# A change to a kernel

A Trainium2 kernel in raw Bass. Each change is traced through the code before it is run; then its result is given, and at the end why.

## The inputs

From the reference program:

~~~python
D_MODEL = 1024
BATCH = 1
SEQ = 256
DEPTH = 2
N_CONV_LAYERS = DEPTH // 2
N_MLA_LAYERS = DEPTH - N_CONV_LAYERS
CONV_WIDTH = 3
V_HEAD_DIM = 128
N_HEADS = D_MODEL // V_HEAD_DIM
QK_NOPE_DIM = 128
QK_ROPE_DIM = 64
KV_LORA_RANK = D_MODEL // 4
Q_LORA_RANK = 3 * D_MODEL // 8
D_FF = -(-8 * D_MODEL // (3 * 256)) * 256
ROPE_THETA = 10000.0
RMS_EPS = 1e-6
Q_BLOCK = 128
DEPTH_2 = 1
CHUNK = 64
LEFT_CHUNKS = 8
A_HEADS = 8
A_HEAD_DIM = 64
A_WIDTH = A_HEADS * A_HEAD_DIM
REL_CLIP = 128
B_HEADS = 4
B_HEAD_DIM = 128
B_WIDTH = B_HEADS * B_HEAD_DIM
CONV_K = 4
PEER_HEADS = 8
N_KEYS = 128
N_EXPERTS = N_KEYS * N_KEYS
PEER_TOPK = 16
D_KEY = 256
PEER_BLOCK = 128
EPS = 1e-6
IN_SIZES = [A_WIDTH, A_WIDTH, A_WIDTH, 2 * B_WIDTH, B_WIDTH, B_WIDTH, B_HEADS, B_HEADS, D_MODEL, D_MODEL]
IN_COLS = sum(IN_SIZES)
_drawn_inputs = setup_inputs
def setup_inputs(seed=0):
    out = dict(first_inputs(seed))
    for name, value in second_inputs(seed + 1).items():
        if name != "x":
            out[name + "_2"] = value
    return out
def setup_inputs(seed=0):
    import zlib
    import numpy as np
    out = dict(_drawn_inputs(seed))
    spreads = {}
    factors = {'conv_ffn_norm_g': 5.12,
     'kv_norm_g': 8.0,
     'kv_latent_norm_g': 8.0,
     'mla_norm_g': 8.0,
     'mla_q_norm_g': 8.0,
     'mla_ffn_norm_g': 5.635,
     'b_ada_2': 3.042,
     'norm1_g_2': 8.0,
     'conv_b_2': 200.0,
     'b_igate_2': 64.0,
     'rel_bias_2': 8.0,
     'mlstm_norm_g_2': 29.341,
     'norm2_g_2': 21.28,
     'final_g_2': 21.281}
    for name, (base, spread) in spreads.items():
        noise = np.random.default_rng([zlib.crc32(name.encode()), seed]).standard_normal(out[name].shape)
        drawn = base * np.exp(spread * noise) if base else spread * noise
        out[name] = __import__('jax').numpy.asarray(drawn.astype(out[name].dtype))
    for name, factor in factors.items():
        out[name] = (out[name] * factor).astype(out[name].dtype)
    return out
~~~

## The kernel

This version passes the check below. Parts that the changes do not touch are left out, as marked.

~~~python
from contextlib import ExitStack
import numpy as np
import concourse.bass as bass
from concourse import mybir
ALU = mybir.AluOpType
ACT = mybir.ActivationFunctionType
F32 = mybir.dt.float32
F32R = mybir.dt.float32r
U32 = mybir.dt.uint32
I32 = mybir.dt.int32
AX = mybir.AxisListType.X
P = 128
T = 256
TB = T // P
D = 1024
DC = D // P
FF = 2816
FT = FF // P
HEADS = 8
NOPE, ROPE = 128, 64
# ... lines 21 to 35 left out
RING = 3
LEAD = 2
STAGES = [("conv_in", 3 * DC), ("conv_out", DC), ("ffn1", 3 * FT), ("latent", 7), ("uq", 6), ("ukv", 4),
          ("attn_out", DC), ("ffn2", 3 * FT), ("proj", 45), ("branch", DC), ("mix_out", DC),
          ("peer_q", 2 * PH), ("peer", 2 * NK)]
FIRST = {}
BLOCKS = 0
for _name, _count in STAGES:
    FIRST[_name] = BLOCKS
    BLOCKS += _count
NORMS = [("conv", DC, 1), ("ffn1", DC, 1), ("mla", DC, 2), ("qlat", QC, 1), ("kvlat", KC, 1), ("ffn2", DC, 1),
         ("final", DC, 0), ("mix", DC, 1), ("peer", DC, 1), ("final2", DC, 0)]
NORM_NO = {n: i for i, (n, _, _) in enumerate(NORMS)}
GAIN = {}
GAINS = 0
for _name, _count in [("conv", DC), ("ffn1", DC), ("kv", DC), ("mla", DC), ("kvlat", KC), ("qlat", QC), ("ffn2", DC),
                      ("final", DC), ("norm1", DC), ("norm2", DC), ("final2", DC), ("mlstm", BH), ("c", DC),
                      ("b_ada", 6 * DC), ("conv_w", CW * DC), ("conv2_w", CK * 2 * BH), ("conv2_b", 2 * BH),
                      ("inv_freq", 1)]:
    GAIN[_name] = GAINS
    GAINS += _count
def block_no(const, trip=None, per_trip=1):
    return (const, trip, per_trip)
def number(block):
    const, trip, per_trip = block
    return const if trip is None else const + trip * (RING * per_trip)
def lap(block):
    const, trip, per_trip = block
    return const // RING if trip is None else const // RING + trip * per_trip
def after(block, k):
    return (block[0] + k,) + block[1:]
def wait(eng, sem, value):
    if isinstance(value, int) and value <= 0:
        return
    eng.wait_ge(sem, value)
# ... lines 71 to 77 left out
for _name, _count in [("ident", P), ("iota", P), ("ones", P), ("mask", 3 * P), ("upto", P), ("past0", P + 1),
# ... lines 79 to 81 left out
def build(nc, stream, ada, gains, consts, positions, x_in, band_bias, gate_bias, sub_keys, out, put_off):
    with ExitStack() as ctx:
        place = [(nc.sbuf_base + 63) // 64 * 64]
        def sem(name):
            return ctx.enter_context(nc.semaphore(name))
        def sb(name, shape, dt=F32):
            t = nc.alloc_sbuf_tensor_at(name, shape, dt, offset=place[0])
            place[0] += (int(np.prod(shape[1:])) * 4 + 31) // 32 * 32
            assert place[0] <= nc.sbuf_usable_end, (name, place[0])
            return t
# ... lines 92 to 97 left out
        gv = sb("gv", [P, GAINS])
        mod = sb("mod", [P, 6 * DC])
# ... lines 100 to 103 left out
        csilu = sb("csilu", [P, DC])
# ... lines 105 to 117 left out
        place[0] = max(arena, peer_at + 8 * P * 4 * 2)
        gates = sb("gates", [P, T, NK])
        place[0] = arena
        yh = sb("yh", [P, DC, T], F32R)
        yl = sb("yl", [P, DC, T], F32R)
# ... lines 123 to 129 stand in the diff
        pr = sb("pr", [P, 2, T])
        pt = sb("pt", [P, 2, 3 * P])
        stat = sb("stat", [P, 4, 2 * AH])
        place[0] = shared
# ... lines 134 to 146 left out
        qn = sb("qn", [P, HEADS, T])
        qpe = sb("qpe", [P, 2, 2, T])
        kn = sb("kn", [P, HEADS, T])
        vm = sb("vm", [P, TB, HEADS, NOPE])
# ... lines 151 to 190 left out
        wk = ctx.enter_context(nc.psum_tensor("wk", [P, 4, 512], F32))
# ... lines 192 to 203 left out
        summed = sem("summed")
        rooted = sem("rooted")
# ... lines 206 to 227 left out
        turned = sem("turned")
        pt_ready = sem("pt_ready")
        mixed = sem("mixed")
        mixed_hi = sem("mixed_hi")
# ... lines 232 to 238 stand in the diff
        mod_ready = sem("mod_ready")
        proj_dve = sem("proj_dve")
        proj_act = sem("proj_act")
        sigmoids = sem("sigmoids")
# ... lines 243 to 285 left out
        def const(name):
            a, b = CONST[name]
            return cst[:, a:b]
        def gain(name, k=0):
            return gv[:, GAIN[name] + k:GAIN[name] + k + 1]
# ... lines 291 to 296 left out
        added = {name: i * DC for i, name in enumerate(["conv_out", "ffn1", "attn_out", "ffn2", "mix_out", "peer"])}
        def attention_base(kind):
            return 0 if kind == "latent" else HEADS
# ... lines 300 to 302 left out
        def _(sp):
            for half in range(2):
                sp.dma_start(h[:, half * 4:half * 4 + 4], x_in[:, half * 4:half * 4 + 4]).then_inc(x_landed[half], 16)
            for n in range(RING):
                sp.dma_start(raw[:, n], stream[n]).then_inc(raw_in[n], 16)
            with sp.Fori(1, BLOCKS // RING) as i:
# ... lines 309 to 314 left out
                sp.dma_start(raw[:, n % RING], stream[n]).then_inc(raw_in[n % RING], 16)
            sp.wait_ge(scaled, scaled_before("final2") + DC)
            sp.dma_start(out, sq[:]).then_inc(out_sent, 16)
            sp.wait_ge(out_sent, 16)
# ... lines 319 to 349 stand in the diff
            p0 = FIRST["peer"]
            pool.wait_ge(lo_ready, p0 + LEAD)
            with pool.Fori(0, EARLY // RING) as t:
                for k in range(RING):
# ... lines 354 to 359 left out
            with pool.Fori(0, EARLY // RING - 1) as t:
# ... lines 361 to 365 left out
        def _(pe):
# ... lines 367 to 374 left out
            def features(blk, bank, ah, al, first_wait=None):
                ready(blk)
                for c in range(DC):
                    if first_wait is not None:
                        pe.wait_ge(normed, first_wait + c + 1)
                    mm = three(wk[:, bank, 0:T], piece(wh, blk, c * P, c * P + P), piece(wl, blk, c * P, c * P + P),
                               ah[:, c], al[:, c], c == 0, c == DC - 1)
                mm.then_inc(block_used, 1)
            def tokens(blk, bank, ah, al, n, first_wait=None):
                ready(blk)
                for c in range(DC):
                    if first_wait is not None:
                        pe.wait_ge(normed, first_wait + c + 1)
                    for b in range(TB):
                        mm = three(wk[:, bank, b * P:b * P + n], ah[:, c, b * P:(b + 1) * P], al[:, c, b * P:(b + 1) * P],
                                   piece(wh, blk, c * P, c * P + n), piece(wl, blk, c * P, c * P + n),
                                   c == 0 and b == 0, c == DC - 1, skip=True)
                mm.then_inc(block_used, 1)
# ... lines 393 to 400 stand in the diff
                if c == n - 1:
                    mm.then_inc(summed, 1)
            def norm_sums(name, first=0):
                for c in range(first, NORMS[NORM_NO[name]][1]):
# ... lines 405 to 407 left out
            def conv_tile(c, blk, first):
                wait(pe, gate_copied, c)
                features(blk, 0, xh, xl, normed_before("conv") if first else None)
                wait(pe, gated, c)
                features(after(blk, 1), 1, xh, xl)
                wait(pe, conved, c)
                features(after(blk, 2), 2, xh, xl)
            conv_tile(0, block_no(0), True)
            with pe.Fori(1, DC) as c:
                conv_tile(c, block_no(0, c), False)
            def add_out(stage, ah, al, done, count, norm):
                for c in range(DC):
                    blk = block_no(FIRST[stage] + c)
                    if c == 0:
                        pe.wait_ge(done, count)
                    wait(pe, res_add, added[stage] + c - 2 if c >= RING else 0)
                    features(blk, blk[0] % RING, ah, al)
                    if c >= 2:
# ... lines 426 to 431 stand in the diff
                def w2(blk, j, start, stop):
                    ready(blk)
                    pe.wait_ge(hid_lo, base + j + 1)
                    for o in range(DC):
                        mm = three(acc_tile(o), piece(wh, blk, o * P, o * P + P), piece(wl, blk, o * P, o * P + P),
                                   hidh[:], hidl[:], start and o % 2 == 0, stop, skip=True)
                    mm.then_inc(block_used, 1)
                b0 = first % RING
                features(block_no(first), b0, xh, xl, normed_before(norm))
                features(block_no(first + 1), (b0 + 1) % RING, xh, xl)
                def triple(j, blk, start):
                    pe.wait_ge(silu_ready, base + j)
                    features(blk, b0, xh, xl)
                    pe.wait_ge(hid_ready, base + j)
                    features(after(blk, 1), (b0 + 1) % RING, xh, xl)
                    w2(after(blk, 2), j - 1, start, False)
                triple(1, block_no(first + 2), True)
                with pe.Fori(2, FT) as j:
                    triple(j, block_no(first - 1, j), False)
                w2(block_no(first + 3 * FT - 1), FT - 1, False, True)
            ffn("ffn1", "ffn1", 0)
            norm_sums("mla")
            base = normed_before("mla")
            for k in range(7):
                blk = block_no(FIRST["latent"] + k)
                wait(pe, lat_read, k - 2)
# ... lines 458 to 467 left out
            for k in range(6):
                blk = block_no(FIRST["uq"] + k)
                wait(pe, uq_read, k - 2)
                ready(blk)
                for t in range(2):
                    for c in range(QC):
                        at = (t * QC + c) * P
                        mm = three(wk[:, k % RING, t * T:(t + 1) * T], piece(wh, blk, at, at + P), piece(wl, blk, at, at + P),
# ... lines 476 to 481 left out
            for k in range(4):
                blk = block_no(FIRST["ukv"] + k)
                wait(pe, ukv_read, k - 1)
                ready(blk)
                b = 2 * (k % 2)
                if k < 2:
                    for t in range(4):
                        for c in range(KC):
                            at = c * 512 + t * P
                            mm = three(wk[:, b + t // 2, (t % 2) * T:(t % 2 + 1) * T], piece(wh, blk, at, at + P),
                                       piece(wl, blk, at, at + P), lath[:, c], latl[:, c], c == 0, c == KC - 1)
                else:
                    for t in range(TB):
                        for c in range(KC):
                            mm = three(wk[:, b + t], lath[:, c, t * P:(t + 1) * P], latl[:, c, t * P:(t + 1) * P],
# ... lines 497 to 503 stand in the diff
                        pe.wait_ge(masked, TB * (h0 + i))
                        r = AHD * (i % 2)
                        for b in range(TB):
                            mm = pe.matmul(wk[:, 3, b * P:b * P + (b + 1) * P], qa[r:r + AHD, i // 2, b * P:(b + 1) * P],
# ... lines 508 to 510 left out
                    for b in range(TB):
                        n = (b + 1) * P
                        unit = TB * (h0 + i) + b
                        wait(pe, masked, unit - 2)
                        bank = wk[:, unit % 3, 0:n]
# ... lines 516 to 521 left out
                def turn(i):
                    n = h0 + i
                    wait(pe, pt_ready, n - 1)
                    for b in range(TB):
                        pe.wait_ge(probs, TB * n + b + 1)
                        for k in range(b + 1):
                            at = (b + k) * P
                            mm = pe.transpose(acc[:, n % 2, at:at + P], pr[:, b, k * P:(k + 1) * P], const("ident"))
                    mm.then_inc(turned, 1)
                def mix(i):
                    n = h0 + i
                    pe.wait_ge(pt_ready, n + 1)
                    if kind == "latent":
                        wait(pe, mixed_lo, i - 1)
# ... lines 536 to 539 left out
                    else:
                        r = AHD * (i % 2)
                        bank = 2 + (i // 2) % 2
                        wait(pe, mixed_lo, HEADS + i // 2 - 1 if i >= 4 else 0)
# ... lines 544 to 549 left out
                for i in range(HEADS):
                    if kind == "band":
                        beside(i, 0)
                    if i + 1 < HEADS:
                        scores(i + 1)
# ... lines 555 to 578 stand in the diff
            def proj(k):
                blk = block_no(FIRST["proj"] + k)
                bank = blk[0] % RING
                if k == 0:
                    tokens(blk, bank, xh, xl, 2 * BH, base)
                elif 9 <= k < 17:
# ... lines 585 to 590 left out
                    for b in range(TB):
                        for c in range(2):
                            mm = three(wk[:, b], xh[:, 2 * s + c, b * P:(b + 1) * P], xl[:, 2 * s + c, b * P:(b + 1) * P],
# ... lines 594 to 607 left out
            def m_scores(unit):
                i, b = divmod(unit, TB)
                n = (b + 1) * P
                pe.wait_ge(decays, i + 1)
                if b == 0:
                    pe.matmul(acc[:, 0, 0:P + 1], const("upto"), rr[:, 0, 0:P + 1], start=True, stop=True)
                else:
                    pe.matmul(acc[:, 0, 0:T + 1], const("upto"), rr[:, 1], start=True, stop=False, skip_group_check=True)
                    pe.matmul(acc[:, 0, 0:P + 1], const("ones"), rr[:, 0, 0:P + 1], start=False, stop=True,
# ... lines 617 to 620 left out
            for unit in range(TB * BH):
                i, b = divmod(unit, TB)
                proj(13 + 2 * unit)
                pe.wait_ge(weighted, unit + 1)
                for k in range(b + 1):
                    mm = pe.transpose(acc[:, 2, k * P:(k + 1) * P], sv[:, k * P:(k + 1) * P], const("ident"))
# ... lines 627 to 633 left out
                wait(pe, m_out, unit)
# ... lines 635 to 639 left out
            for i in range(BH):
                wait(pe, m_gated, i - 1)
                for b in range(TB):
                    mm = pe.transpose(acc[:, i % 2, b * P:(b + 1) * P], hb[:, b, i], const("ident"))
                mm.then_inc(m_turned, 1)
            pe.wait_ge(m_gated, BH)
            def two_more(i, half):
                if 30 + 2 * i + half < 45:
                    proj(30 + 2 * i + half)
            attention("band", two_more)
            pe.wait_ge(mixed_lo, HEADS + AH // 2)
            pe.wait_ge(m_lo, BH)
            pe.wait_ge(proj_act, 30)
            for k in range(DC):
                blk = block_no(FIRST["branch"] + k)
                ready(blk)
                wait(pe, branch_sum, k - 1)
                for s in range(2):
                    for c in range(4):
                        at = (4 * s + c) * P
                        mm = three(wk[:, 2 * (k % 2) + s, 0:T], piece(wh, blk, at, at + P), piece(wl, blk, at, at + P),
                                   yh[:, 4 * s + c], yl[:, 4 * s + c], c == 0, c == 3)
                mm.then_inc(block_used, 1)
            add_out("mix_out", xh, xl, branch_lo, DC, "peer")
            base = normed_before("peer")
            for k in range(2 * PH):
                blk = block_no(FIRST["peer_q"] + k)
                wait(pe, qp_ready, k - 2)
# ... lines 668 to 670 left out
            for n in range(4 * TB):
                b, g = divmod(n, 4)
                wait(pe, key_read, n - 3)
# ... lines 674 to 677 left out
            p0 = FIRST["peer"]
# ... lines 679 to 684 left out
            with pe.Fori(1, EARLY_CHOICE // RING - 1) as t:
                for k in range(RING):
                    early(t * RING + k, k, block_no(p0 + k, t))
            for i in range(EARLY_CHOICE - RING, EARLY_CHOICE):
                if i == EARLY_CHOICE - 1:
                    pe.wait_ge(keys_ready, TB)
                    pe.wait_ge(key_read, 4 * TB)
                    for b in range(TB):
                        for s in range(3):
                            mm = pe.transpose(acc[:, b, s * P:(s + 1) * P], key[:, b, s].rearrange("p h k -> p (h k)"),
                                              const("ident"))
# ... lines 696 to 748 left out
        def _(sc_e):
            def hi(blk):
                n = number(blk)
                sc_e.wait_ge(raw_in[blk[0] % RING], (lap(blk) + 1) * 16)
                wait(sc_e, block_used, n - (RING - 1))
# ... lines 754 to 760 left out
            def square(name, c, src, src_sem=None, src_base=0):
                if c == 0:
                    wait(sc_e, normed, normed_before(name))
# ... lines 764 to 766 left out
            def norm(name, src, src_sem=None, src_base=0, splits=(), first=0):
                n = NORMS[NORM_NO[name]][1]
                sc0 = scaled_before(name)
                nc.scalar.preload_act_table(ACT.Sqrt)
                for c in range(first, n):
                    square(name, c, src, src_sem, src_base)
                sc_e.wait_ge(summed, NORM_NO[name] + 1)
                nc.scalar.activation(sd[:], wk[:, 3, 0:T], ACT.Sqrt, bias=cols[:, 0:1], scale=1.0 / (n * P)
                                     ).then_inc(rooted, 1)
                for s, (dst, off, b) in enumerate(splits):
                    for c in range(n):
                        sc_e.wait_ge(scaled, sc0 + s * n + c + 1)
                        if b is None:
                            ins = nc.scalar.activation(dst[:, off + c], sq[:, c], ACT.Copy)
                        else:
                            ins = nc.scalar.activation(dst[:, off + c], sq[:, c], ACT.Identity,
                                                       bias=mod[:, b * DC + c:b * DC + c + 1])
                        ins.then_inc(normed_hi, 1)
            sc_e.dma_start(gv[:], gains).then_inc(const_in, 16)
# ... lines 786 to 795 left out
            nc.scalar.activation(csilu[:], gv[:, GAIN["c"]:GAIN["c"] + DC], ACT.Silu).then_inc(csilu_ready, 1)
# ... lines 797 to 799 left out
            def conv_tile(c, blk):
                ahead(blk)
                used(blk)
                wait(sc_e, gated, c)
                nc.scalar.activation(gc[:], wk[:, 0, 0:T], ACT.Copy).then_inc(gate_copied, 1)
# ... lines 805 to 807 left out
                dst = yh[:, c] if isinstance(c, int) else yh[:, bass.ds(c, 1)].rearrange("p a t -> p (a t)")
                nc.scalar.activation(dst, cv[:, 2], ACT.Copy).then_inc(conved_hi, 1)
# ... lines 810 to 812 left out
            def add_out(stage, norm_name):
                for c in range(DC):
                    ahead(block_no(FIRST[stage] + c))
                    if c >= 1:
                        square(norm_name, c - 1, h, res_add, added[stage])
            add_out("conv_out", "ffn1")
            def ffn(stage, norm_name, turn, res):
                first = FIRST[stage]
                base = turn * FT
                b0 = first % RING
                norm(norm_name, h, res_add, res, splits=[(xh, 0, None)], first=DC - 1)
                def silu(blk, j):
                    used(blk)
                    wait(sc_e, hid_ready, base + j)
                    nc.scalar.activation(sg[:], wk[:, b0, 0:T], ACT.Silu).then_inc(silu_ready, 1)
                def split_hid(j, used_before):
                    sc_e.wait_ge(hid_ready, base + j + 1)
                    sc_e.wait_ge(block_used, used_before)
                    nc.scalar.activation(hidh[:], hid[:], ACT.Copy).then_inc(hid_hi, 1)
                ahead(block_no(first))
                silu(block_no(first), 0)
                ahead(block_no(first + 1))
                def triple(j, blk):
                    ahead(blk)
                    split_hid(j - 1, number(blk))
                    silu(blk, j)
                    ahead(after(blk, 1))
                    ahead(after(blk, 2))
                triple(1, block_no(first + 2))
                with sc_e.Fori(2, FT) as j:
                    triple(j, block_no(first - 1, j))
                last = block_no(first + 3 * FT - 1)
                split_hid(FT - 1, number(last))
                ahead(last)
# ... lines 847 to 857 left out
            def attention(kind, beside=None):
                h0 = attention_base(kind)
                def exps(i):
                    for b in range(TB):
                        sc_e.wait_ge(masked, TB * (h0 + i) + b + 1)
                        wait(sc_e, turned, h0 + i)
                        nc.scalar.activation(pr[:, b, 0:(b + 1) * P], sc[:, b, 0:(b + 1) * P], ACT.Exp,
                                             bias=stat[:, 0, TB * i + b:TB * i + b + 1],
                                             accum_out=stat[:, 1, TB * i + b:TB * i + b + 1]).then_inc(expd, 1)
                def keep_hi(j):
                    if kind == "latent":
                        sc_e.wait_ge(mixed, j + 1)
                        nc.scalar.activation(yh[:, j], acc[:, 2 + j % 2, 0:T], ACT.Copy).then_inc(mixed_hi, 1)
                    elif j % 2 == 1:
                        sc_e.wait_ge(mixed, h0 + j + 1)
                        nc.scalar.activation(yh[:, j // 2], acc[:, 2 + (j // 2) % 2, 0:T], ACT.Copy).then_inc(mixed_hi, 1)
                exps(0)
                for i in range(HEADS):
                    if beside:
                        beside(i, 0)
                    n = h0 + i
                    sc_e.wait_ge(turned, n + 1)
                    wait(sc_e, mixed, n - 1)
                    nc.scalar.activation(pt[:, n % 2], acc[:, n % 2, 0:3 * P], ACT.Copy).then_inc(pt_ready, 1)
                    if i + 1 < HEADS:
                        exps(i + 1)
                    if beside:
                        beside(i, 1)
                    if i >= 1:
                        keep_hi(i - 1)
                keep_hi(HEADS - 1)
# ... lines 889 to 893 left out
            def proj(k):
# ... lines 895 to 903 left out
                if k in (12, 16):
                    dst = vb[:].rearrange("p b h d -> p b (h d)") if k == 12 else va[:].rearrange("p b h d -> p b (h d)")
                    nc.scalar.activation(dst, wk[:, 0:2], ACT.Copy).then_inc(proj_act, 1)
                elif k < 25:
                    dst = qa[:, k - 17] if k < 21 else ka[:, k - 21]
                    nc.scalar.activation(dst, src, ACT.Copy).then_inc(proj_act, 1)
                else:
                    dst = ob[:, k - 25] if k < 29 else (ga if k < 37 else gb)[:, (k - 29) % DC]
                    nc.scalar.activation(dst, src, ACT.Tanh, scale=0.5).then_inc(proj_act, 1)
                    sc_e.wait_ge(proj_act, k - 14)
                    nc.scalar.activation(dst, dst, ACT.Copy, scale=0.5, bias=0.5).then_inc(sigmoids, 1)
# ... lines 915 to 929 left out
            for unit in range(TB * BH):
# ... lines 931 to 934 left out
                wait(sc_e, m_mixed, unit)
# ... lines 936 to 955 left out
            for k in range(2 * PH):
# ... lines 957 to 959 left out
                nc.scalar.activation(qp[:, k], wk[:, blk[0] % RING, 0:T], ACT.Copy).then_inc(qp_ready, 1)
# ... lines 961 to 966 left out
            def activate(blk, i, k):
                used(blk)
                nc.scalar.activation(acts[:, k], wk[:, k, 0:T], ACT.Gelu_apprx_tanh).then_inc(act_ready, 1)
# ... lines 970 to 1028 left out
            def later(blk, i, k):
# ... lines 1030 to 1032 left out
                nc.scalar.activation(acts[:, k], wk[:, k, 0:T], ACT.Gelu_apprx_tanh).then_inc(act_ready, 1)
# ... lines 1034 to 1042 left out
            with sc_e.Fori(0, (NK - 2 - EARLY) // RING - 1) as t:
# ... lines 1044 to 1049 left out
            norm("final2", h, res_add, 5 * DC)
        @block.vector
        def _(dve):
            v = nc.vector
            done = [0]
            def chain(ins):
                done[0] += 1
                ins.then_inc(step, 1)
                dve.wait_ge(step, done[0])
# ... lines 1059 to 1068 left out
            def norm(name, src, splits=(), dst=None):
                n = NORMS[NORM_NO[name]][1]
                sc0, hi0 = scaled_before(name), normed_before(name)
                dve.wait_ge(rooted, NORM_NO[name] + 1)
                wait(dve, scaled, sc0)
                wait(dve, normed, hi0)
                chain(v.reciprocal(rs[:], sd[:]))
                def scale(g, c, to):
                    v.scalar_tensor_tensor(out=to, in0=src[:, c], scalar=g(c), in1=rs[:], op0=ALU.mult,
                                           op1=ALU.mult).then_inc(scaled, 1)
                if dst is not None:
                    for c in range(n):
                        scale(dst[0], c, dst[1][:, c])
                    return
                for s, (g, th, tl, off, shift) in enumerate(splits):
                    def rest(c):
                        dve.wait_ge(normed_hi, hi0 + s * n + c + 1)
                        a, b = sq[:, c], th[:, off + c].bitcast(F32)
                        if shift is None:
                            ins = v.tensor_tensor(tl[:, off + c], a, b, ALU.subtract)
                        else:
                            ins = v.scalar_tensor_tensor(out=tl[:, off + c], in0=a, in1=b, op0=ALU.add, op1=ALU.subtract,
                                                         scalar=mod[:, shift * DC + c:shift * DC + c + 1])
                        ins.then_inc(normed, 1)
                    for c in range(n):
                        if s > 0:
                            dve.wait_ge(normed, hi0 + (s - 1) * n + c + 1)
                        scale(g, c, sq[:, c])
                        if c >= 1:
                            rest(c - 1)
                    rest(n - 1)
            def gain_of(name):
                return lambda c: gain(name, c)
# ... lines 1102 to 1112 left out
            norm("conv", h, splits=[(gain_of("conv"), xh, xl, 0, None)])
            chain(v.tensor_copy(ang[:, 0], pos_i[:]))
            chain(v.tensor_scalar(ang[:, 1], ang[:, 0], gain("inv_freq"), None, ALU.mult))
            chain(v.tensor_scalar(ang[:, 2], ang[:, 1], float(1 / (2 * np.pi)), ROUND, ALU.mult, ALU.add))
            chain(v.tensor_scalar(ang[:, 2], ang[:, 2], -ROUND, None, ALU.add))
            for k, part in enumerate(TWO_PI_PARTS):
                chain(v.scalar_tensor_tensor(out=ang[:, 1], in0=ang[:, 2], scalar=-part, in1=ang[:, 1],
                                             op0=ALU.mult, op1=ALU.add))
# ... lines 1121 to 1123 left out
            def conv_tile(c, blk):
# ... lines 1125 to 1127 left out
                w0 = GAIN["conv_w"]
                taps = gv[:, w0:w0 + CW * DC]
# ... lines 1130 to 1133 left out
                wait(dve, conv_step, c * CW)
                wait(dve, conved_lo, c)
                v.tensor_tensor(z[:, CW - 1:], gc[:], wk[:, 1, 0:T], ALU.mult).then_inc(gated, 1)
# ... lines 1137 to 1140 left out
                v.scalar_tensor_tensor(out=cv[:, 1], in0=z[:, 1:T + 1], scalar=at(taps, 1, CW), in1=cv[:, 0],
                                       op0=ALU.mult, op1=ALU.add).then_inc(conv_step, 1)
                dve.wait_ge(conv_step, c * CW + 2)
                v.scalar_tensor_tensor(out=cv[:, 0], in0=z[:, 2:T + 2], scalar=at(taps, 2, CW), in1=cv[:, 1],
                                       op0=ALU.mult, op1=ALU.add).then_inc(conv_step, 1)
# ... lines 1146 to 1148 left out
                v.tensor_tensor(cv[:, 2], cv[:, 0], wk[:, 2, 0:T], ALU.mult).then_inc(conved, 1)
                dve.wait_ge(conved_hi, c + 1)
                tile = (lambda t: t[:, c]) if isinstance(c, int) else \
                    (lambda t: t[:, bass.ds(c, 1)].rearrange("p a t -> p (a t)"))
                v.tensor_tensor(tile(yl), cv[:, 2], tile(yh).bitcast(F32), ALU.subtract).then_inc(conved_lo, 1)
# ... lines 1154 to 1163 stand in the diff
                        ins = v.tensor_tensor(h[:, c], h[:, c], src, ALU.add)
                    else:
                        ins = v.scalar_tensor_tensor(out=h[:, c], in0=src, scalar=factor(c), in1=h[:, c], op0=ALU.mult,
# ... lines 1167 to 1173 stand in the diff
                norm(norm_name, h, splits=[(gain_of(norm_name), xh, xl, 0, None)])
                def product(blk, j):
                    used(blk)
                    dve.wait_ge(silu_ready, base + j + 1)
                    wait(dve, hid_lo, base + j)
                    v.tensor_tensor(hid[:], sg[:], wk[:, (b0 + 1) % RING, 0:T], ALU.mult).then_inc(hid_ready, 1)
                def rest(j):
                    dve.wait_ge(hid_hi, base + j + 1)
                    v.tensor_tensor(hidl[:], hid[:], hidh[:].bitcast(F32), ALU.subtract).then_inc(hid_lo, 1)
                ahead(block_no(first))
                ahead(block_no(first + 1))
                product(block_no(first + 1), 0)
                def triple(j, blk):
                    ahead(blk)
                    rest(j - 1)
# ... lines 1189 to 1204 stand in the diff
                blk = block_no(FIRST["latent"] + k)
                ahead(blk)
                used(blk)
                b = blk[0] % RING
                if k < 2:
                    v.tensor_copy(lat[:, k], wk[:, b, 0:T]).then_inc(lat_read, 1)
                elif k == 3:
                    x1, x2 = wk[:, (b - 1) % RING, 0:T], wk[:, b, 0:T]
# ... lines 1213 to 1219 left out
                    v.tensor_tensor(kpe[:, 1], rt[:, 1, T:2 * T], rt[:, 0, T:2 * T], ALU.add).then_inc(lat_read, 1)
                elif k > 3:
                    v.tensor_copy(lat[:, KC + k - 4], wk[:, b, 0:T]).then_inc(lat_read, 1)
            norm("qlat", lat[:, KC:], splits=[(gain_of("qlat"), lath, latl, KC, None)])
            for k in range(6):
                blk = block_no(FIRST["uq"] + k)
                ahead(blk)
                if k == 0:
                    norm("kvlat", lat, splits=[(gain_of("kvlat"), lath, latl, 0, None)])
                used(blk)
                b = k % RING
                if k < 4:
                    v.tensor_copy(qn[:, 2 * k:2 * k + 2], wk[:, b].rearrange("p (a t) -> p a t", a=2)).then_inc(uq_read, 1)
                elif k == 5:
                    x1 = wk[:, (b - 1) % RING].rearrange("p (a t) -> p a t", a=2)
                    x2 = wk[:, b].rearrange("p (a t) -> p a t", a=2)
                    dve.wait_ge(lat_read, 7)
                    for s in range(2):
# ... lines 1238 to 1245 left out
                        ins = v.tensor_tensor(qpe[:, 1, s], rt[:, 1, T:2 * T], rt[:, 0, T:2 * T], ALU.add)
                        chain(ins)
                    v.engine_nop().then_inc(uq_read, 2)
            for k in range(4):
                blk = block_no(FIRST["ukv"] + k)
# ... lines 1251 to 1253 left out
                if k < 2:
                    v.tensor_copy(kn[:, 4 * k:4 * k + 4].rearrange("p a t -> p (a t)"),
                                  wk[:, b:b + 2].rearrange("p a t -> p (a t)")).then_inc(ukv_read, 1)
                else:
                    a = 4 * (k - 2)
                    v.tensor_copy(vm[:, :, a:a + 4].rearrange("p b a d -> p b (a d)"), wk[:, b:b + 2]).then_inc(ukv_read, 1)
            v.engine_nop().then_inc(trig, 1)
            def attention(kind, beside=None):
                h0 = attention_base(kind)
                def mask(i, b):
# ... lines 1264 to 1266 left out
                    wait(dve, expd, unit - 1)
                    if kind == "latent":
                        m, scale, src = const("mask")[:, b * P:b * P + n], MLA_SCALE, wk[:, unit % 3, 0:n]
                    else:
                        m, scale, src = bias[:, i, b * P:b * P + n], AHD ** -0.5, wk[:, 3, b * P:b * P + n]
                    chain(v.scalar_tensor_tensor(out=sc[:, b, 0:n], in0=src, scalar=scale, in1=m,
                                                 op0=ALU.mult, op1=ALU.add))
# ... lines 1274 to 1287 left out
                for i in range(HEADS + 1):
                    if beside and i < HEADS:
                        beside(i, 0)
                    if i + 1 < HEADS:
                        softmax(i + 1)
                    if beside and i < HEADS:
                        beside(i, 1)
                    if i >= 1:
                        j = i - 1
                        if kind == "latent":
                            dve.wait_ge(mixed_hi, j + 1)
                            v.tensor_tensor(yl[:, j], acc[:, 2 + j % 2, 0:T], yh[:, j].bitcast(F32), ALU.subtract
                                            ).then_inc(mixed_lo, 1)
                        elif j % 2 == 1:
# ... lines 1302 to 1318 stand in the diff
                blk = block_no(FIRST["proj"] + k)
                ahead(blk)
                if k == 0:
                    dve.wait_ge(band_in, 48)
                    used(blk)
                    for b in range(TB):
                        ins = v.tensor_tensor(gt[:, b], wk[:, blk[0] % RING, b * P:b * P + 2 * BH], gbias[:], ALU.add)
# ... lines 1326 to 1329 left out
                elif k < 9:
                    used(blk)
                    c = k - 1
                    w0 = GAIN["conv2_w"] + CK * c
                    wait(dve, conv2, k - 1)
                    v.tensor_copy(u[:, CK - 1:], wk[:, blk[0] % RING, 0:T]).then_inc(proj_dve, 1)
                    dve.wait_ge(proj_dve, k + 1)
                    chain(v.tensor_scalar(uc[:, 0], u[:, 0:T], gv[:, w0:w0 + 1], gain("conv2_b", c), ALU.mult, ALU.add))
                    for t in range(1, CK):
                        if t == CK - 1:
                            wait(dve, silu2, k - 1)
                        ins = v.scalar_tensor_tensor(out=uc[:, t], in0=u[:, t:t + T], scalar=gv[:, w0 + t:w0 + t + 1],
                                                     in1=uc[:, t - 1], op0=ALU.mult, op1=ALU.add)
# ... lines 1343 to 1356 left out
            ident, past = const("ident"), (const("past0"), const("past1"))
            chain(v.memset(rr[:], 0.0))
            def m_decays(i):
                wait(dve, decay_sums, TB * i)
                for b in range(TB):
                    n = (b + 1) * P
                    chain(v.tensor_scalar(rr[:, b, 0:n + 1], past[b], gt[:, b, BH + i:BH + i + 1], None, ALU.mult))
                    ins = v.scalar_tensor_tensor(out=rr[:, b, b * P + 1:n + 1], in0=ident, scalar=gt[:, b, i:i + 1],
                                                 in1=rr[:, b, b * P + 1:n + 1], op0=ALU.mult, op1=ALU.add)
# ... lines 1366 to 1369 left out
            def m_weigh(unit):
# ... lines 1371 to 1376 left out
                chain(v.tensor_tensor(dm[:, 1:n + 1], acc[:, 0, 1:n + 1], const("mask")[:, b * P:b * P + n], ALU.add))
# ... lines 1378 to 1389 left out
            for unit in range(TB * BH):
                i, b = divmod(unit, TB)
# ... lines 1392 to 1409 left out
            for i in range(BH):
                dve.wait_ge(m_turned, i + 1)
                wait(dve, m_lo, i - 1)
                wait(dve, m_hi, i - 1)
# ... lines 1414 to 1417 left out
            attention("band", lambda i, half: proj(30 + 2 * i + half) if 30 + 2 * i + half < 45 else None)
            dve.wait_ge(sigmoids, 20)
            for k in range(DC):
                blk = block_no(FIRST["branch"] + k)
# ... lines 1422 to 1424 left out
                v.tensor_tensor(uc[:, 0], ga[:, k], wk[:, b, 0:T], ALU.mult).then_inc(step, 1)
                done[0] += 1
                chain(v.tensor_tensor(uc[:, 1], gb[:, k], wk[:, b + 1, 0:T], ALU.mult))
                wait(dve, branch_lo, k)
                v.tensor_tensor(uc[:, 2], uc[:, 0], uc[:, 1], ALU.add).then_inc(branch_sum, 1)
                dve.wait_ge(branch_hi, k + 1)
                v.tensor_tensor(xl[:, k], uc[:, 2], xh[:, k].bitcast(F32), ALU.subtract).then_inc(branch_lo, 1)
            add_out("mix_out", columns(mod, 2 * DC))
            norm("peer", h, splits=[(columns(modg[:, 1]), xh, xl, 0, 3)])
# ... lines 1434 to 1499 left out
            def weigh(i, k, key_1):
                wait(dve, w_hi, i)
                wait(dve, w_lo, i)
# ... lines 1503 to 1550 left out
            for c in range(DC):
                v.scalar_tensor_tensor(out=h[:, c], in0=acc_tile(c), scalar=mod[:, 5 * DC + c:5 * DC + c + 1], in1=h[:, c],
                                       op0=ALU.mult, op1=ALU.add).then_inc(res_add, 1)
# ... lines 1554 to 1559 left out
def kernel(x, positions, conv_norm_g, conv_w_in, conv_w, conv_w_out, conv_ffn_norm_g, conv_ffn_w13, conv_ffn_w2,
# ... lines 1561 to 1571 left out
    def ffn(w13, w2):
        gu = pieces(f(w13)[0]).reshape(2, FT, P, 1024)
        o = f(w2)[0].reshape(FT, P, D)
        order = [gu[0, 0], gu[1, 0]]
        for j in range(1, FT):
            order += [gu[0, j], gu[1, j], o[j - 1]]
        return np.stack(order + [o[FT - 1]])
    blocks.append(ffn(conv_ffn_w13, conv_ffn_w2))
    dkv = f(w_dkv)
    half = ROPE // 2
# ... lines 1582 to 1646 left out
~~~

## The check

Each version is built for the chip and then run in the instruction-level simulator with its race detector on. The run must end, and the outputs must be finite and agree with the reference within bounds. A version can fail by a data race, a semaphore race, a deadlock, NaN or inf, wrong values, a read of memory that it has not written, or a refusal by the build. The simulator fills memory that was never written with NaN and refuses most reads of bytes that still belong to an earlier tile.

## Change 1, to the kernel above

~~~diff
--- before.py
+++ after.py
@@ -123,7 +123,6 @@
         sq = sb("sq", [P, DC, T])
         ada_acc = sb("ada_acc", [P, 6, D])
         ada_w = sb("ada_w", [P, 2, D])
-        ada_p = sb("ada_p", [P, D])
         shared = place[0]
         place[0] = arena + 2 * 8192
         sc = sb("sc", [P, 2, T])
@@ -232,7 +231,6 @@
         mixed_lo = sem("mixed_lo")
         ada_in = [sem("ada_in0"), sem("ada_in1")]
         csilu_ready = sem("csilu_ready")
-        ada_scaled = sem("ada_scaled")
         ada_added = sem("ada_added")
         ada_done = sem("ada_done")
         mod_summed = sem("mod_summed")
@@ -319,31 +317,11 @@
         @block.gpsimd
         def _(pool):
             pool.wait_ge(csilu_ready, 1)
-            def load(n):
-                part, k = divmod(n, DC)
-                pool.dma_start(ada_w[:, n % 2], ada[k * P:(k + 1) * P, part * D:(part + 1) * D]).then_inc(ada_in[n % 2], 16)
-            def load_next(n):
-                if n + 2 < 6 * DC:
-                    load(n + 2)
-            load(0)
-            load(1)
             for n in range(6 * DC):
                 part, k = divmod(n, DC)
-                pool.wait_ge(ada_in[n % 2], (n // 2 + 1) * 16)
-                if k == 0:
-                    pool.tensor_scalar(ada_acc[:, part], ada_w[:, n % 2], csilu[:, k:k + 1], None, ALU.mult
-                                       ).then_inc(ada_scaled, 1)
-                    pool.wait_ge(ada_scaled, n + 1)
-                    load_next(n)
-                else:
-                    wait(pool, ada_added, part * (DC - 1) + k - 1)
-                    pool.tensor_scalar(ada_p[:], ada_w[:, n % 2], csilu[:, k:k + 1], None, ALU.mult
-                                       ).then_inc(ada_scaled, 1)
-                    pool.wait_ge(ada_scaled, n + 1)
-                    load_next(n)
-                    pool.tensor_tensor(ada_acc[:, part], ada_acc[:, part], ada_p[:], ALU.add).then_inc(ada_added, 1)
-            pool.wait_ge(ada_added, 6 * (DC - 1))
-            pool.wait_ge(mod_summed, 1)
+                wait(pool, ada_added, n - 1)
+                pool.dma_start(ada_w[:, n % 2], ada[k * P:(k + 1) * P, part * D:(part + 1) * D]).then_inc(ada_in[n % 2], 16)
+            pool.wait_ge(mod_summed, 6)
             pool.dma_start(bias[:], band_bias).then_inc(band_in, 16)
             pool.dma_start(sk[:], sub_keys).then_inc(band_in, 16)
             pool.dma_start(gbias[:], gate_bias).then_inc(band_in, 16)
@@ -393,8 +371,6 @@
             def norm_sum(name, c):
                 if c == 0:
                     wait(pe, rooted, NORM_NO[name])
-                    if name == "ffn2":
-                        pe.wait_ge(mod_ready, 1)
                 pe.wait_ge(squares, squares_before(name) + c + 1)
                 n = NORMS[NORM_NO[name]][1]
                 mm = pe.matmul(wk[:, 3, 0:T], const("ones"), sq[:, c], start=c == 0, stop=c == n - 1)
@@ -426,6 +402,12 @@
                         norm_sum(norm, c - 2)
                 norm_sums(norm, DC - 2)
             add_out("conv_out", yh, yl, conved_lo, DC, "ffn1")
+            def mod_sums(part):
+                pe.wait_ge(ada_added, (part + 1) * DC)
+                for j in range(part * DC, (part + 1) * DC):
+                    mm = pe.matmul(wk[:, 3, T + j:T + j + 1], ada_acc[:, part, (j % DC) * P:(j % DC + 1) * P],
+                                   const("ones")[:, 0:1], start=True, stop=True)
+                mm.then_inc(mod_summed, 1)
             def ffn(stage, norm, turn):
                 first = FIRST[stage]
                 base = turn * FT
@@ -497,7 +479,7 @@
                                        piece(wh, blk, c * 512, c * 512 + 512), piece(wl, blk, c * 512, c * 512 + 512),
                                        c == 0, c == KC - 1)
                 mm.then_inc(block_used, 1)
-            def attention(kind, beside):
+            def attention(kind, beside=None):
                 h0 = attention_base(kind)
                 def scores(i):
                     if kind == "band":
@@ -555,24 +537,19 @@
                     turn(i)
                     if kind == "band":
                         beside(i, 1)
-                    else:
-                        beside(i)
                     if i >= 1:
                         mix(i - 1)
                 mix(HEADS - 1)
             pe.wait_ge(ukv_read, 4)
             pe.wait_ge(trig, 3)
-            pe.wait_ge(ada_added, 6 * (DC - 1))
-            def mod_sums(i):
-                for j in range(6 * i, 6 * i + 6):
-                    mm = pe.matmul(wk[:, 3, j:j + 1], ada_acc[:, j // DC, (j % DC) * P:(j % DC + 1) * P],
-                                   const("ones")[:, 0:1], start=True, stop=True)
-                if i == HEADS - 1:
-                    mm.then_inc(mod_summed, 1)
-            attention("latent", mod_sums)
+            attention("latent")
             add_out("attn_out", yh, yl, mixed_lo, HEADS, "ffn2")
+            for part in range(4):
+                mod_sums(part)
             ffn("ffn2", "ffn2", 1)
             norm_sums("final")
+            for part in range(4, 6):
+                mod_sums(part)
             norm_sums("mix")
             pe.wait_ge(mod_ready, 1)
             base = normed_before("mix")
@@ -1154,10 +1131,22 @@
             conv_tile(0, block_no(0))
             with dve.Fori(1, DC) as c:
                 conv_tile(c, block_no(0, c))
-            def add_out(stage, factor=None):
+            def ada_piece(n):
+                part, k = divmod(n, DC)
+                dve.wait_ge(ada_in[n % 2], (n // 2 + 1) * 16)
+                if k == 0:
+                    v.tensor_scalar(ada_acc[:, part], ada_w[:, n % 2], csilu[:, k:k + 1], None, ALU.mult
+                                    ).then_inc(ada_added, 1)
+                else:
+                    dve.wait_ge(ada_added, n)
+                    v.scalar_tensor_tensor(out=ada_acc[:, part], in0=ada_w[:, n % 2], scalar=csilu[:, k:k + 1],
+                                           in1=ada_acc[:, part], op0=ALU.mult, op1=ALU.add).then_inc(ada_added, 1)
+            def add_out(stage, factor=None, beside=None):
                 for c in range(DC):
                     blk = block_no(FIRST[stage] + c)
                     ahead(blk)
+                    if beside:
+                        beside(c)
                     used(blk)
                     src = wk[:, blk[0] % RING, 0:T]
                     if factor is None:
@@ -1167,7 +1156,7 @@
                                                      op1=ALU.add)
                     ins.then_inc(res_add, 1)
             add_out("conv_out")
-            def ffn(stage, norm_name, turn):
+            def ffn(stage, norm_name, turn, pieces_of):
                 first = FIRST[stage]
                 base = turn * FT
                 b0 = first % RING
@@ -1189,16 +1178,18 @@
                     ahead(after(blk, 1))
                     product(after(blk, 1), j)
                     ahead(after(blk, 2))
-                triple(1, block_no(first + 2))
-                with dve.Fori(2, FT) as j:
-                    triple(j, block_no(first - 1, j))
+                for j in range(1, FT):
+                    triple(j, block_no(first + 3 * j - 1))
+                    if j <= len(pieces_of):
+                        ada_piece(pieces_of[j - 1])
                 last = block_no(first + 3 * FT - 1)
                 rest(FT - 1)
                 ahead(last)
                 used(last)
                 for c in range(DC):
                     v.tensor_tensor(h[:, c], h[:, c], acc_tile(c), ALU.add).then_inc(res_add, 1)
-            ffn("ffn1", "ffn1", 0)
+            dve.wait_ge(csilu_ready, 1)
+            ffn("ffn1", "ffn1", 0, range(0, 21))
             norm("mla", h, splits=[(gain_of("kv"), xh, xl, 0, None), (gain_of("mla"), yh, yl, 0, None)])
             dve.wait_ge(trig, 2)
             for k in range(7):
@@ -1302,17 +1293,23 @@
                             dve.wait_ge(mixed_hi, HEADS + j // 2 + 1)
                             v.tensor_tensor(yl[:, j // 2], acc[:, 2 + (j // 2) % 2, 0:T], yh[:, j // 2].bitcast(F32),
                                             ALU.subtract).then_inc(mixed_lo, 1)
-            attention("latent")
-            dve.wait_ge(mod_summed, 1)
-            chain(v.tensor_tensor(mod[:], wk[:, 3, 0:6 * DC], gv[:, GAIN["b_ada"]:GAIN["b_ada"] + 6 * DC], ALU.add))
+            def piece_of_head(i, half):
+                if half == 1:
+                    ada_piece(21 + i)
+            attention("latent", piece_of_head)
+            def piece_of_block(c):
+                if c in (1, 3, 5):
+                    ada_piece(29 + c // 2)
+            add_out("attn_out", beside=piece_of_block)
+            ffn("ffn2", "ffn2", 1, range(32, 6 * DC))
+            norm("final", h, dst=(gain_of("final"), h))
+            dve.wait_ge(mod_summed, 6)
+            chain(v.tensor_tensor(mod[:], wk[:, 3, T:T + 6 * DC], gv[:, GAIN["b_ada"]:GAIN["b_ada"] + 6 * DC], ALU.add))
             for s, name in enumerate(["norm1", "norm2"]):
                 part = mod[:, (3 * s + 1) * DC:(3 * s + 2) * DC]
                 chain(v.scalar_tensor_tensor(out=modg[:, s], in0=part, scalar=1.0,
                                              in1=gv[:, GAIN[name]:GAIN[name] + DC], op0=ALU.add, op1=ALU.mult))
             v.engine_nop().then_inc(mod_ready, 1)
-            add_out("attn_out")
-            ffn("ffn2", "ffn2", 1)
-            norm("final", h, dst=(gain_of("final"), h))
             chain(v.memset(u[:, 0:CK - 1], 0.0))
             norm("mix", h, splits=[(columns(modg[:, 0]), xh, xl, 0, 0)])
             def proj(k):
~~~

### Trace

1. The hunks in order.
- `ada_p` is removed; `shared = place[0]` moves down by 4096 bytes.
- Semaphore `ada_scaled` is removed.
- Pool: the products and adds go; it only loads `ada_w[:, n % 2]` after `ada_added >= n - 1`, then waits `mod_summed >= 6` before the `bias`, `sk`, `gbias` loads.
- PE `norm_sum`: the wait on `mod_ready` for "ffn2" goes.
- PE `mod_sums(part)`: eight matmuls into `wk[:, 3, T + j]`, one `mod_summed` increment per part.
- PE `attention`: no `beside` for "latent".
- PE order: parts 0 to 3 after `add_out("attn_out")`, parts 4 and 5 after `norm_sums("final")`.
- DVE `ada_piece(n)`: multiplies and accumulates into `ada_acc`, increments `ada_added`; `add_out` gets `beside`.
- DVE `ffn`: `Fori` unrolled, pieces placed between triples; wait on `csilu_ready`.
- DVE: pieces 21 to 31 in attention and `attn_out`; the `mod` add moves after `norm("final")` and reads `wk[:, 3, T:T + 48]`.

2. Are all 48 pieces issued, in order? FT = 22, so j runs 1 to 21. In ffn1 `range(0, 21)` gives pieces 0 to 20. `piece_of_head` with half 1 and i = 0 to 7 gives 21 to 28. `piece_of_block` at c = 1, 3, 5 gives 29, 30, 31. In ffn2 `range(32, 48)` has 16 entries, at j = 1 to 16. The total is 48, ascending, and `ada_added` ends at 48.

3. Does the unrolled block number match? The old `block_no(first - 1, j)` has number first − 1 + 3j and slot (first − 1) % 3. The new `first + 3 * j - 1` has the same number, slot and lap, since (first − 1 + 3j) // 3 = (first − 1) // 3 + j. At j = 1 it is first + 2, the old peeled trip.

4. The ring `ada_w`. Loads 0 and 1 go without a wait (values −1 and 0 are skipped). Load 2 waits `ada_added >= 1`, so piece 0 has finished reading slot 0. Load 47 waits for 46, which covers piece 45, the previous reader of slot 1. Piece n waits `ada_in[n % 2] >= (n // 2 + 1) * 16`: 16, 16, 32, and 384 for n = 47. Load n + 2 cannot start before piece n ends, so each semaphore has one DMA in flight and the Trainium skill's DMA page warning on shared semaphores does not apply.

5. The accumulation. For k > 0, `dve.wait_ge(ada_added, n)` holds until pieces 0 to n − 1 are complete, so the read of `ada_acc[:, part]` follows its write. For k = 0 the piece is a first write to a fresh part. Increments of piece n − 1 (k = 7) and piece n (k = 0) come from one in-order engine, so the counts keep their meaning. `csilu` is read after `dve.wait_ge(csilu_ready, 1)`. All operands are fp32 SBUF starting at partition 0, legal on DVE, and (w · s) + acc is the old sum.

6. Do the PE waits form a cycle? Part 3 needs `ada_added >= 32`; piece 31 comes at c = 5 of the DVE `add_out("attn_out")`, which needs only blocks that PE issued earlier. Parts 4 and 5 need 40 and 48, reached by j = 16 of ffn2. Pool's `mod_summed >= 6` feeds `band_in`, first waited on at `proj(0)`, after part 5. Pool's loads wait only on `csilu_ready` and on earlier pieces. No cycle appears.

7. Is the `mod` source intact? Columns are T + j = 256 to 303 of a 512-column bank, apart from the norm sums in `0:T`. Each matmul has `start=True`, which clears written-bits over the bank but keeps data. Parts 0 to 3 are issued after the "ffn2" group stops, parts 4 and 5 after "final" stops and before "mix" starts, so no open group loses its bits. Printed ffn2 lines of PE write only banks `b0` and `(b0 + 1) % RING` of `wk`, below 3. The columns hold the right values if accesses are ordered.

8. Who else touches bank 3 while parts 0 to 3 write it? PE `add_out("attn_out")` ends with `norm_sums("ffn2", 6)`, whose last matmul does `mm.then_inc(summed, 1)`. ScalarE in `norm("ffn2")` runs `sc_e.wait_ge(summed, NORM_NO[name] + 1)` (value 6) and then `activation(sd[:], wk[:, 3, 0:T], ACT.Sqrt, ...)`, a read of bank 3 on all 128 partitions. The next PE lines are `mod_sums(0)`: `pe.wait_ge(ada_added, 8)`, met since ffn1, then matmuls into `wk[:, 3, 256:257]` onward, on all 128 partitions. The question is whether anything holds these matmuls until the Sqrt ends. The signal of that end is `rooted >= 6`. PE waits on `rooted` only in `norm_sum` at c = 0, which for "ffn2" asks for 5 and for "final" asks for 6 much later. The values 8, 16, 24 and 32 of `ada_added` come from pieces issued before the DVE `norm("ffn2")`, which carry no knowledge of `rooted` at 6. The reverse order is absent too: the Sqrt waits for nothing that `mod_sums` increments. The Trainium skill's PSUM page states that two engines on one bank and quadrant collide even at disjoint columns. The 32 matmuls and the Sqrt are released by the same matmul, so this is an unordered bank conflict.

9. The second site. After `norm_sums("final")` raises `summed` to 7, ScalarE reads `wk[:, 3, 0:T]` again, while parts 4 and 5 start at once, `ada_added` being 48 already. No `rooted >= 7` wait precedes them, so the conflict of step 8 repeats.

10. The moved `mod` read and the removed wait. The old `pe.wait_ge(mod_ready, 1)` kept norm sums out of bank 3 until DVE had read it. Now `norm_sums("mix")` stands before `pe.wait_ge(mod_ready, 1)`. Its matmuls wait on `rooted >= 7` and on `squares`; the body of `square` is left out. DVE scales eight chunks of `h` in `norm("final")` and then reads `wk[:, 3, 256:304]` after `mod_summed >= 6`. The "mix" sums can begin once `h` is scaled, and no printed line puts them after or before that read. This is a third conflict on bank 3, PE write against DVE read.

11. Longer life of `ada_acc` and `ada_w`. They stay in use to part 5. `bias`, `sk` and `gbias` load after `mod_summed >= 6`, past all uses. Tensors placed from `shared` lie above them. `sc`, `pr`, `pt`, `stat` start at arena + 16384, inside `sq` (yh and yl take 8192 bytes each): 2048 + 2048 + 3072 + 256 = 7424 bytes, within 8192. Other placements are left out. The readers of `mod` come after the move: the DVE `norm("mix")` follows the chained adds, and the ScalarE bias read follows `scaled`.

12. Weighing. Counts, ring and values hold, and no deadlock or illegal operand shows. The first fault is step 8: PE writes bank 3 right after raising `summed`, with no order against the Sqrt read, on every schedule. Steps 9 and 10 give two later chances of the same kind. The remaining doubt is that the columns are disjoint, so a check by address alone would stay silent. The forecast is a data race as a PSUM bank conflict on `wk[:, 3]`.

Verdict before the run: it fails with a data race (chance of passing: 22 in 100).

### Result

The version failed with a data race.

~~~text
PsumBankConflict: PSUM bank conflict (core 0): Activation READ(wk) and the earlier PE WRITE(wk) both use PSUM bank 3, partitions 0-31, and nothing orders them: the earlier instruction is PE instruction #3027 and engine Activation is only synchronized with PE instructions through #3017.
Prior Instruction I-1805 :  PE Matmult out=[dt.float32@wk_set+1801:[[2048, 128], [1, 1]]] in=[dt.float32@cst_58_set+256:[[1282, 128], [1, 1]], dt.float32@ada_acc_73_set+1152:[[6144, 128], [1, 128]]] start_tensor_calc=True stop_tensor_calc=True tile_size=(128, 128) tile_position=(0, 0) 
Current Instruction I-5907 : ACT Activation wait:S[summed]>=6 out=[dt.float32@sd_61_set:[[256, 128], [1, 256]]] in=[dt.float32@wk_set+1536:[[2048, 128], [1, 256]], dt.float32@cols_59_set:[[4, 128], [1, 1]], 0.0009765625, 0] func=ActivationFunctionType.Sqrt  update:S[rooted]++1
~~~

## Trying a fix

Step 8 found it: I-1805 is part 1's matmul with j = 9 (column 1801 = 1536 + 256 + 9), I-5907 the "ffn2" Sqrt. Steps 9 and 10 name the sibling sites. PE needs `rooted` 6 and 7 before its parts, and `mod_ready` before the "mix" sums.

~~~diff
--- before.py
+++ after.py
@@ -545,12 +545,14 @@
             attention("latent")
             add_out("attn_out", yh, yl, mixed_lo, HEADS, "ffn2")
+            pe.wait_ge(rooted, NORM_NO["ffn2"] + 1)
             for part in range(4):
                 mod_sums(part)
             ffn("ffn2", "ffn2", 1)
             norm_sums("final")
+            pe.wait_ge(rooted, NORM_NO["final"] + 1)
             for part in range(4, 6):
                 mod_sums(part)
+            pe.wait_ge(mod_ready, 1)
             norm_sums("mix")
-            pe.wait_ge(mod_ready, 1)
             base = normed_before("mix")
             def proj(k):
~~~

Each Sqrt now ends before PE writes the `mod` columns, and the DVE read ends before the "mix" sums. No cycle appears: both Sqrts need only sums already issued, and `mod_ready` needs `mod_summed` at 6 and the "final" norm, not "mix". The DVE read already follows `rooted` at 7, so it cannot meet the Sqrt. The main doubt is placements in left-out lines that may overlap the longer-lived `ada_acc`; this seems the smaller risk. Chance of passing: 85 in 100.

The patched version passed the check.

The pass confirms that the conflict at the "ffn2" Sqrt is gone, though the version was not run on a chip. The patch cures it: PE now waits for the end of the reader itself. Nothing tested the `rooted` wait before parts 4 and 5 or the earlier `mod_ready` wait alone. Given up is the freedom of parts 0 to 3 to overlap the "ffn2" Sqrt, of parts 4 and 5 to overlap the "final" Sqrt, and of the "mix" sums to start before `mod_ready`.

## Why change 1 failed

Two engines may not use one PSUM bank and quadrant unordered, even at disjoint columns; the Trainium skill's page "PSUM — Partial Sum Buffer" says so. Before the change `mod_sums` ran inside the latent attention, and the first "ffn2" norm sum, and so the Sqrt, came after `mod_ready`.

On a chip an overlap raises `PSUM_COLLISION` and can give the Sqrt wrong data, by that page (not run).

The trace in hindsight. Step 8 decided it, and it holds. The result settles the doubt of step 12: disjoint columns do not keep the check silent. The conflicts of steps 9 and 10 were not reached by the failing run; the patched version orders both sites, so whether each alone would have failed was not run. Steps 9 and 10 rested on the ScalarE calls for the "final" and "mix" norms, whose lines are left out, and step 10 also on the left-out body of `square`. Step 11 rested on left-out placements and took AH = 8, whose line is left out.

To carry over. When matmuls are moved or given spare columns of a PSUM bank, list every other engine's access to that bank in the same quadrants, at any column, around the new position and find the wait that orders each pair. A matmul issued right after the one that releases a reader of the same bank needs a wait that is met only after that reader has ended, or a reader that waits for this matmul too, or another bank, or other quadrants.
